# A change to a kernel

A Trainium2 kernel in Tile. Each change is traced through the code before it is run; then its result is given, and at the end why.

## The inputs

From the reference program:

~~~python
D_MODEL = 1024
BATCH = 1
SEQ = 1024
DEPTH = 2
GRID_W = 64
CTX_LEN = 256
HD = 64
D_A = D_MODEL // 2
D_B = D_MODEL - D_A
H_A = D_A // (2 * HD)
H_B = D_B // HD
QBLK = 128
WIN_R = 8
WIN_C = 16
ROPE_THETA = 10000.0
D_RNN = D_MODEL
N_RG_BLOCKS = 8
RG_BW = D_RNN // N_RG_BLOCKS
RG_C = 8.0
CONV_RNN = 4
D_FF = ((8 * D_MODEL // 3 + 127) // 128) * 128
CONV_FFN = 3
N_EVEN = (DEPTH + 1) // 2
N_ODD = DEPTH // 2
DEEPNORM_ALPHA = (2 * DEPTH) ** 0.25
DEEPNORM_BETA = (8 * DEPTH) ** -0.25
NORM_EPS = 1e-5
kernel_name = 'hybrid_diffattn_natten_rglru_dit'
_drawn_inputs = setup_inputs
def setup_inputs(seed: int = 0) -> dict:
    key = jax.random.key(seed)
    keys = list(jax.random.split(key, 40))
    f32 = jnp.float32
    def nrm(shape, scale):
        return jax.random.normal(keys.pop(), shape, f32) * scale
    u = jax.random.uniform(keys.pop(), (N_ODD, 2, D_RNN), f32, 0.81, 0.998)
    s = u ** (1.0 / RG_C)
    beta = DEEPNORM_BETA
    return {
        'x': nrm((BATCH, SEQ, D_MODEL), 1.0),
        'c': nrm((BATCH, D_MODEL), 1.0),
        'ctx': nrm((BATCH, CTX_LEN, D_MODEL), 1.0),
        'c_ctx': nrm((D_MODEL,), 1.0),
        'ada_w': nrm((DEPTH, D_MODEL, 6 * D_MODEL), 0.5 * D_MODEL ** -0.5),
        'ada_b': nrm((DEPTH, 6 * D_MODEL), 0.01),
        'ln1_g': 1.0 + nrm((DEPTH, D_MODEL), 0.02),
        'ln1_b': nrm((DEPTH, D_MODEL), 0.02),
        'ln2_g': 1.0 + nrm((DEPTH, D_MODEL), 0.02),
        'ln2_b': nrm((DEPTH, D_MODEL), 0.02),
        'ffn_w_up': nrm((DEPTH, D_MODEL, 2 * D_FF), D_MODEL ** -0.5),
        'ffn_conv_w': nrm((DEPTH, CONV_FFN, 2 * D_FF), CONV_FFN ** -0.5),
        'ffn_conv_b': nrm((DEPTH, 2 * D_FF), 0.01),
        'ffn_w_down': nrm((DEPTH, D_FF, D_MODEL), beta * D_FF ** -0.5),
        'att_w_in': nrm((N_EVEN, D_MODEL, 3 * (D_A + D_B)), D_MODEL ** -0.5),
        'att_w_out': nrm((N_EVEN, D_A + D_B, D_MODEL), beta * (D_A + D_B) ** -0.5),
        'diff_lq1': nrm((N_EVEN, HD), 0.1),
        'diff_lk1': nrm((N_EVEN, HD), 0.1),
        'diff_lq2': nrm((N_EVEN, HD), 0.1),
        'diff_lk2': nrm((N_EVEN, HD), 0.1),
        'diff_subln_g': 1.0 + nrm((N_EVEN, 2 * HD), 0.02),
        'na_rpb': nrm((N_EVEN, H_B, 2 * WIN_R - 1, 2 * WIN_C - 1), 0.02),
        'rnn_w_in': nrm((N_ODD, D_MODEL, 2 * D_RNN), D_MODEL ** -0.5),
        'rnn_conv_w': nrm((N_ODD, CONV_RNN, D_RNN), CONV_RNN ** -0.5),
        'rnn_conv_b': nrm((N_ODD, D_RNN), 0.01),
        'rg_a_param': jnp.log(s) - jnp.log1p(-s),
        'rg_wa': nrm((N_ODD, 2, N_RG_BLOCKS, RG_BW, RG_BW), RG_BW ** -0.5),
        'rg_ba': nrm((N_ODD, 2, N_RG_BLOCKS, RG_BW), 0.01),
        'rg_wx': nrm((N_ODD, 2, N_RG_BLOCKS, RG_BW, RG_BW), RG_BW ** -0.5),
        'rg_bx': nrm((N_ODD, 2, N_RG_BLOCKS, RG_BW), 0.01),
        'rnn_w_out': nrm((N_ODD, D_RNN, D_MODEL), beta * D_RNN ** -0.5),
    }
def setup_inputs(seed=0):
    import zlib
    import numpy as np
    out = dict(_drawn_inputs(seed))
    spreads = {}
    factors = {'ctx': 3.754,
     'ada_b': 5.01,
     'ffn_conv_b': 34.593,
     'diff_lq1': 8.0,
     'diff_lk1': 8.0,
     'diff_lq2': 8.0,
     'diff_lk2': 8.0,
     'diff_subln_g': 52.436,
     'na_rpb': 64.0,
     'rnn_conv_b': 8.0,
     'rg_ba': 64.0,
     'rg_bx': 64.0}
    for name, (base, spread) in spreads.items():
        noise = np.random.default_rng([zlib.crc32(name.encode()), seed]).standard_normal(out[name].shape)
        drawn = base * np.exp(spread * noise) if base else spread * noise
        out[name] = jnp.asarray(drawn.astype(out[name].dtype))
    for name, factor in factors.items():
        out[name] = (out[name] * factor).astype(out[name].dtype)
    return out
~~~

## The kernel

This version passes the check below. Parts that the changes do not touch are left out, as marked.

~~~python
# ... lines 1 to 4 stand in the diff
import concourse.tile as tile
from concourse import mybir
F32 = mybir.dt.float32
F32R = mybir.dt.float32r
AF = mybir.ActivationFunctionType
ALU = mybir.AluOpType
AX = mybir.AxisListType
PSUM = bass.MemoryType.PSUM
DRAM = bass.MemoryType.DRAM
P = 128
D = 1024
KD = D // P
TL = 1024
TC = 256
T = TL + TC
NT = T // P
NTL = TL // P
GW = 64
DFF = 2816
KF = DFF // P
# ... lines 25 to 32 left out
FINISH = "PPPPMMDD"
# ... lines 34 to 37 left out
C_END = C_RG + 48
class Kernel:
    def __init__(self, nc, tc, es, a):
        self.nc, self.tc, self.a, self.es = nc, tc, a, es
# ... lines 42 to 45 left out
        self.const = self.pool(es, "const", 1)
        self.ring = self.pool(es, "ring", 3)
        self.aring = None
        d = es.enter_context(tc.tile_pool(name="dram", bufs=1, space=DRAM))
        self.qk_s = [d.tile([P, T], F32, name=f"qk_s{i}", tag=f"qk_s{i}") for i in range(16)]
        self.v_s = d.tile([NT, P, D], F32, name="v_s", tag="v_s")
        self.att_s = d.tile([KD, P, T], F32, name="att_s", tag="att_s")
        self.g_s = d.tile([KF, P, T], F32, name="g_s", tag="g_s")
        self.x_s = [d.tile([NT, P, D], F32, name=f"x_s{i}", tag=f"x_s{i}") for i in range(3)]
        self.gate_s = d.tile([2, 2, KD, 2, P], F32, name="gate_s", tag="gate_s")
        self.r_s = d.tile([KD, P, TL], F32, name="r_s", tag="r_s")
    def pool(self, es, name, bufs, space=bass.MemoryType.SB, **kw):
        return es.enter_context(self.tc.tile_pool(name=name, bufs=bufs, space=space,
                                                  reuse_waits="tile", **kw))
# ... lines 60 to 65 left out
    def in_turn(self, key, first, last=None):
# ... lines 67 to 72 left out
    def split(self, raw, h, l, sub=None):
        self.cast = self.nc.scalar.copy(h, raw)
        (sub or self.nc.vector).tensor_sub(l, raw, h.bitcast(F32))
    def load_split(self, pool, src, shape, tag, rbufs, bufs, sub=None, cast=None):
        raw = pool.tile(shape, F32, name=tag + "r", tag=tag + "r", bufs=rbufs)
# ... lines 78 to 97 left out
    def setup(self):
# ... lines 99 to 103 left out
        self.s4 = c.tile([P, KD, 4], F32R, name="s4")
# ... lines 105 to 109 left out
        self.cv = c.tile([P, C_END], F32, name="cv")
# ... lines 111 to 134 left out
    def fold(self, i, l_ln, ln, l_mod, sh, sc, n=2):
# ... lines 136 to 139 left out
        A, B = self.modA[i][:, :, :n], self.modB[i][:, :, :n]
# ... lines 141 to 143 left out
    def ada(self, pool, jobs, b):
        nc = self.nc
        nr = max(2 if l == 0 or part < 2 else 1 for l, part in jobs)
        rows = pool.tile([P, nr, D], F32, name="c_rows")
        self.ld(rows, self.a["c_rows"][:nr].unsqueeze(0).to_broadcast([P, nr, D]))
        nc.scalar.activation(rows, rows, AF.Silu)
        bias = pool.tile([P, 2, 6, KD], F32, name="ada_b")
        self.ld(bias, self.a["ada_b"])
        for l, part in jobs:
            n = 2 if l == 0 or part < 2 else 1
            assert n <= nr
            sums = pool.tile([P, KD, 2], F32, name="sums", tag="sums", bufs=2)
            for k in range(KD):
                w = self.ring.tile([P, D], F32, name="wr", tag="wr")
                self.ld(w, self.a["ada_w"][l, part, k])
                for s in range(n):
                    out = w if s == n - 1 else self.banks(b, w=D)
                    nc.vector.scalar_tensor_tensor(out, w, 1.0, rows[:, s], op0=ALU.mult, op1=ALU.mult,
                                                   accum_out=sums[:, k, s:s + 1])
                if k < KD - 1:
                    yield
            nc.vector.scalar_tensor_tensor(
                self.modc[l][:, part, :, :n], sums[:, :, :n], 1.0 if part in (1, 4) else 0.0,
                bias[:, l, part].unsqueeze(2).to_broadcast([P, KD, n]), op0=ALU.add, op1=ALU.add)
            if part in (2, 5):
                row = (pool.tile([KD, 2, P], F32, name="row", tag="row") if n == 2 else
                       self.ln.tile([P, 512], F32, name="m", tag="m", bufs=2)[:KD, :2 * P].rearrange(
                           "k (s c) -> k s c", s=2))
                ps = self.bank()[:KD, :n * P]
                for s in range(n):
                    nc.tensor.transpose(ps[:, s * P:(s + 1) * P], self.modc[l][:, part, :, s], self.ident)
                nc.scalar.copy(row[:, :n], ps.rearrange("k (s c) -> k s c", s=n))
                self.st(self.gate_s[l, part // 3, :, :n], row[:, :n])
            yield
    def rows_to_channels(self, pool, ps, bias, dsts):
        nc = self.nc
        rows = pool.tile([5, 512], F32, name="ada_rows", tag="ada_rows", bufs=2)
        self.ld(rows[4:5], bias)
        nc.scalar.copy(rows[0:4], ps[0:4])
        pc = self.bank()
        for j in range(4):
            i = nc.tensor.matmul(pc[:, 2 * j:2 * j + 2], rows[:, j * P:(j + 1) * P],
# ... lines 186 to 189 left out
        for i, (dst, part) in enumerate(dsts):
            dst, src = dst.rearrange("p a b -> p (a b)"), pc[:, i * n:(i + 1) * n]
            if part in (1, 4):
# ... lines 193 to 195 left out
    def alloc_h(self, es, **kw):
        pool = self.pool(es, "h", 1, **kw)
        self.hh = pool.tile([P, KD, T], F32R, name="hh")
        self.hl = pool.tile([P, KD, T], F32R, name="hl")
    def alloc_q(self, es, ctx):
        pool = self.pool(es, "hq", 1, side="right")
        two = lambda name, w=(KD // 2, 512): tuple(pool.tile([P, *w], F32R, name=name + i) for i in "hl")
        self.q = {n: two(n) for n in ("b11", "b21", "b22")}
        self.hc = two("hc", (KD, TC)) if ctx else None
        self.es12 = ExitStack()
        p12 = self.pool(self.es12, "m12", 1, side="right")
        self.m12 = [p12.tile([P, 512], F32, name=f"m12{k}", tag=f"m12{k}") for k in range(KD // 2)]
    def modulate_q(self, ys, t0, fold):
        nc = self.nc
        half, s = t0 // 4, int(t0 >= NTL)
        n, c0 = len(ys) * P, t0 % 4 * P
        A, B = self.modA[fold], self.modB[fold]
        for k in range(KD):
            pt = self.bank()
            for i, y in enumerate(ys):
                nc.tensor.transpose(pt[:, i * P:(i + 1) * P], y[:, k * P:(k + 1) * P], self.ident)
            raw = half == 1 and k < KD // 2
            m = (self.m12[k][:, c0:c0 + n] if raw else
                 self.ln.tile([P, 512], F32, name="m", tag="m", bufs=2)[:, :n])
            nc.scalar.activation(m, pt[:, :n], AF.Identity, scale=A[:, k, s:s + 1], bias=B[:, k, s:s + 1])
            if not raw:
                q = (self.hc if s else self.q["b22" if half else "b21" if k >= KD // 2 else "b11"])
                h, l = (i[:, k if s else k % (KD // 2), c0:c0 + n] for i in q)
# ... lines 224 to 262 stand in the diff
            self.mm3(out, (w[0][:, k], w[1][:, k]),
                     (self.hh[:, k, c0:c0 + cn], self.hl[:, k, c0:c0 + cn]), k == 0, k == KD - 1)
            next(more, None)
    def qkv(self, esa):
        nc, a = self.nc, self.a
        with ExitStack() as es:
            pool = self.pool(es, "qkv", 1)
            hh, hl, m = self.hh, self.hl, self.modc[0]
            self.spare((7,))
            with ExitStack() as es1:
                vp = self.pool(es1, "vproj", 1)
                wv = []
                def w_v(half, k):
                    raw = self.ring.tile([P, 512], F32, name="wvr", tag="wr")
                    h = vp.tile([P, 512], F32R, name="wvh", tag=f"wvh{k}")
                    lo = vp.tile([P, 512], F32R, name="wvl", tag=f"wvl{k}")
                    self.ld(raw, a["w_v"][half, k])
                    self.split(raw, h, lo, nc.gpsimd)
                    wv.append((h, lo))
                def v_part(half, t, ps, ks):
                    sl = slice(t * P, (t + 1) * P)
                    for k in ks:
                        self.mm3(ps, (hh[:, k, sl], hl[:, k, sl]), wv[8 * half + k], k == 0,
                                 k == KD - 1)
                    if k == KD - 1:
                        v = vp.tile([P, 512], F32, name="v", tag="v", bufs=2)
                        nc.scalar.copy(v, ps)
                        self.st(self.v_s[t, :, half * 512:half * 512 + 512], v)
                self.ld_key, self.pe_key = "start", "start_pe"
                for q in range(4):
                    rows = self.banks(7)
                    for c in range(4):
                        raw = self.sets[0].tile([P, 2, 512], F32, name="ada_raw",
                                                tag=("kh0", "kh1", "kl0", "kl1", "v")[(4 * q + c) % 5])
                        w = [self.ring.tile([P, 2, 512], F32R, name="w" + i, tag="wq", bufs=6)
                             for i in "hl"]
                        self.ld(raw, a["ada0"][q, :, 2 * c:2 * c + 2])
                        n = 2 if q == 0 and c in (0, 3) else 1
                        for i in range(n):
                            sl = slice(i * 2 // n, (i + 1) * 2 // n)
                            self.split(raw[:, sl], w[0][:, sl], w[1][:, sl],
                                       nc.gpsimd if q and c % 2 == 0 else nc.vector)
                        for k, j in itertools.product(range(2), range(2)):
                            self.in_turn("start_pe", nc.tensor.matmul(
                                rows[0:4], self.s4[:, 2 * c + k], w[j][:, k],
                                start=c + k + j == 0, stop=c * k * j == 3))
                    if q:
                        for t in range(3):
                            v_part(0, t, self.banks(t), (2 * q - 1,))
                    self.rows_to_channels(pool, rows, a["ada0_b"][q:q + 1],
# ... lines 313 to 316 left out
                    for k in (2 * q, 2 * q + 1):
# ... lines 318 to 320 left out
                        for t0, tn in CHUNKS if k % 2 == 0 else ((0, TL), (TL, TC)):
                            t1, s = t0 + tn, int(t0 >= TL)
# ... lines 323 to 343 left out
            with ExitStack() as es1:
                qp = self.pool(es1, "qkproj", 1)
                more = self.ada(qp, [(0, p) for p in (2, 3, 4, 5)] + [(1, 0), (1, 1)], 0)
# ... lines 347 to 383 left out
    def heads(self, n, out, sub=None):
# ... lines 385 to 387 left out
        parts = []
        v = pool.tile([P, NT, P], F32, name="v", tag="v")
        out.append((parts, v))
        for m in range(2):
            rows = slice(m * 64, m * 64 + 64)
# ... lines 393 to 430 left out
    def attention(self):
        with ExitStack() as es:
# ... lines 433 to 435 left out
            units = [(d, h, b) for h in range(4) for b in range(NTL + 1)]
# ... lines 437 to 439 left out
            steps = [self.first] + [o.unit(*u) for o, *u in units[1:]]
# ... lines 441 to 448 left out
            def f(i, n=1):
                if due and due[0][0] <= i:
                    for _ in range(n):
                        if next(due[0][1], 0) == 0:
                            due.pop(0)
                            break
            for i in range(nd):
                last = i == nd - 1
# ... lines 457 to 501 left out
    def gates(self, pool, l, which, n):
        out = []
        for s in range(n):
            g = pool.tile([P, D], F32, name=f"g{s}")
            src = self.gate_s[l, which, :, s].unsqueeze(0)
            self.ld(g.rearrange("p (k c) -> p k c", k=KD), src.to_broadcast([P, KD, P]))
            out.append(g)
        return out
    def ln_vecs(self, pool, l, which):
        out = []
        for i in range(2):
            t_ = pool.tile([P, D], F32, name=f"lnv{i}")
            self.bcast_row(t_, self.a["lnv"][l * 4 + which * 2 + i:l * 4 + which * 2 + i + 1])
            out.append(t_)
        return out
    def ln_tile(self, pool, y, x, last):
        nc = self.nc
        s4 = pool.tile([P, 4], F32, name="s4", tag="s4", bufs=4)
        sm, nm, sq, rs = (s4[:, i:i + 1] for i in range(4))
# ... lines 521 to 525 left out
        if not last:
# ... lines 527 to 529 left out
    def modulate(self, ys, t0, fold):
        nc = self.nc
        s = 0 if t0 < NTL else 1
        n = len(ys) * P
        A, B = self.modA[fold], self.modB[fold]
        sl = slice(t0 * P, t0 * P + n)
        for k in range(KD):
# ... lines 537 to 539 left out
            m = self.ln.tile([P, 512], F32, name="m", tag="m", bufs=2)
            nc.scalar.activation(m[:, :n], pt[:, :n], AF.Identity, scale=A[:, k, s:s + 1],
                                 bias=B[:, k, s:s + 1])
            nc.vector.tensor_copy(self.hh[:, k, sl], m[:, :n])
            nc.vector.tensor_sub(self.hl[:, k, sl], m[:, :n], self.hh[:, k, sl].bitcast(F32))
            yield
    def spare(self, which):
        which = itertools.cycle(which)
        self.bank = lambda: self.banks(next(which))
    def banks(self, i, n=1, w=None):
        return self.pb[:, i * 512:i * 512 + (w or n * 512)]
    def proj_ln(self, src, w, nk, l, which, nt, x_in, x_out, nx, fold, sizes, more=(), held={},
                begun=None, early=False, quarters=False):
        nc = self.nc
        left = []
        with ExitStack() as es:
# ... lines 556 to 561 stand in the diff
                group, units = units[:size], units[size:]
                t0, t1 = group[0][0], group[-1][0] + 1
                n = (t1 - t0) * P
                acc = [self.banks(i) for i in range(size)]
                self.spare(range(min(size, 7), 8))
                steps = 0
                ready = []
                before = self.chain(left)
                self.pe_key = "pj_first" if which == 0 and (l == 0 or t0 == 0) else None
                for k in range(nk):
                    if k == nk - 1:
# ... lines 573 to 581 stand in the diff
                    if tail and t0 == 0:
                        ah, al = self.hh[:, k, :512], self.hl[:, k, :512]
                    else:
                        hl = (self.sets[0].tile([P, T], F32R, name="a", tag=("qs0", "kh0", "kl0")[k % 3])
                              if first else
                              self.aring.tile([P, T], F32R, name="a", tag=f"a{next(self.aslot)}"))
                        ah, al = hl[:, 0:512], hl[:, 512:1024]
                    if t0 == 0 and k in held:
                        ar = held[k]
                    else:
                        ar = (self.sets[0].tile([P, 512], F32, name="ar", tag=("qr", "kr", "v")[k % 3])
                              if first else
                              self.aring.tile([P, 512], F32, name="ar", tag="ar", bufs=3))
                        self.ld(ar[:, :n], src[k, :, t0 * P:t1 * P])
                    self.split(ar[:, :n], ah[:, :n], al[:, :n])
                    ready.append((k, ah, al, wh, wl))
                    if not units and nk - keep <= k < nk - 1:
                        continue
                    work = [(u, r) for r in ready for u in range(size)]
                    if len(ready) > 1:
                        work = [(u, r) for u in range(size) for r in ready]
                        self.pe_key = f"pj{l}{which}"
                    ready = []
                    for u, (kk, ah, al, wh, wl) in work:
                        if steps % 2 and steps > 1:
                            next(more, None)
                        t, half = group[u]
                        ts = slice((t - t0) * P, (t - t0 + 1) * P)
                        hs = slice(half * 512, half * 512 + 512)
                        self.mm3(acc[u], (ah[:, ts], al[:, ts]), (wh[:, hs], wl[:, hs]),
                                 kk == 0, kk == nk - 1)
                        steps += 1
                        if steps >= 8 and steps % 4 == 0:
                            next(before, None)
                self.pe_key = None
                for _ in before:
                    pass
                if begun and t0 == 0:
                    begun()
                full = [t for t, half in group if half == 1]
                last = lambda t: fold is None and FINISH[t] in "DM"
                sums = {}
                def norm(t):
                    x = pool.tile([P, D], F32, name="x", tag="x", bufs=3)
# ... lines 626 to 631 stand in the diff
                        nm, rs = sums[t]
                        for hs in halves:
                            nc.vector.scalar_tensor_tensor(y[:, hs], y[:, hs], nm, gb[0][:, hs],
                                                           op0=ALU.add, op1=ALU.mult)
                        if FINISH[t] == "M":
                            for hs in halves:
                                nc.scalar.mul(y[:, hs], y[:, hs], rs)
                                nc.gpsimd.tensor_add(y[:, hs], y[:, hs], gb[1][:, hs])
                            self.st(x_out[t], y)
                            return
                        for hs in halves:
                            nc.vector.scalar_tensor_tensor(y[:, hs], y[:, hs], rs, gb[1][:, hs],
                                                           op0=ALU.mult, op1=ALU.add)
                            self.st(x_out[t][:, hs], y[:, hs])
                        return
                    xn = pool.tile([P, D], F32, name="xn", tag="xn", bufs=2)
                    nc.gpsimd.tensor_mul(xn, y, gb[0])
                    nc.gpsimd.tensor_add(xn, xn, gb[1])
                    self.st(x_out[t], xn)
                for (t, half), o in zip(group, acc):
                    hs = slice(half * 512, half * 512 + 512)
                    if half == 0:
                        ys[t] = self.ln.tile([P, T], F32, name="y", tag=f"y{t % 5}")[:, :D]
                    nc.vector.tensor_mul(ys[t][:, hs], o, gt[t >= NTL][:, hs])
                    if half == 1 and not units:
                        norm(t)
# ... lines 658 to 668 stand in the diff
                if quarters:
                    for q in range(3):
# ... lines 671 to 682 stand in the diff
            for _ in left[0]:
                yield
            left.pop(0)
    def conv(self, c, u, cvw):
        nc, n = self.nc, u.shape[-1]
        nc.scalar.activation(c, u, AF.Identity, scale=cvw[:, 1:2], bias=cvw[:, 3:4])
        nc.vector.scalar_tensor_tensor(c[:, 1:], u[:, :n - 1], cvw[:, 0:1], c[:, 1:],
# ... lines 690 to 696 stand in the diff
            r = self.ring.tile([P, KD, P], F32, name="wr", tag="wr")
            self.ld(r, self.a["w_up"][l, part * KF + j])
            raw.append(r)
        yield
        (a11, a12), (a21, a22) = ((r[:, :half], r[:, half:]) for r in raw)
        def parts(x, sub):
            i = next(self.wslot)
            w = (self.ring.tile([P, 2, half, P], F32R, name="wq", tag="wq", bufs=6) if i < 6 else
                 self.aring.tile([P, T], F32R, name="aq", tag=f"a{i - 6}")[:, :D].rearrange(
                     "p (i k c) -> p i k c", i=2, k=half))
            self.split(x, w[:, 0], w[:, 1], sub)
            return w
        def tmp():
# ... lines 710 to 761 stand in the diff
                return t_
# ... lines 763 to 768 stand in the diff
                if i == "p1":
                    small[j, 1] = copy(A)
                elif i == "p2":
# ... lines 772 to 799 stand in the diff
                    self.st(self.g_s[j, :, :n], g[:, :n])
                    del made[j], making[j]
            for at, (j, i) in enumerate(seq):
                for jj, ii in seq[at:at + self.AHEAD]:
                    make(jj, wants(ii))
                A, B, C = (self.banks(3 * (j % 2) + b) for b in range(3))
                X = self.banks(6 + j % 2)
                w = made[j]
                self.pe_key = "up" if at < 4 else None
# ... lines 809 to 814 stand in the diff
                        p = w[("a11", "a12") [k // half] if i == "cg" else ("a21", "a22")[k // half]]
                        self.mm3(o, (p[:, 0, k % half], p[:, 1, k % half]),
# ... lines 817 to 832 stand in the diff
    def rnn(self, left):
        nc, a = self.nc, self.a
        left = self.chain(left)
        es = ExitStack()
        pool = self.pool(es, "rnn", 1)
        ap = self.cv[:, C_RG:C_RG + 16]
        t16 = lambda n: pool.tile([P, 16], F32, name=n)
        z, e, s, q, ac, cf, pcf = (t16(n) for n in ("z", "e", "s", "q", "ac", "cf", "pcf"))
# ... lines 841 to 856 left out
        big = lambda tag, bufs=1, w=T, dt=F32: pool.tile([P, w], dt, name=tag, tag=tag, bufs=bufs)
        px, py, pg = self.banks(0, w=T), self.banks(3, w=TL), self.banks(5, w=T)
# ... lines 859 to 861 left out
        def lane(i, n):
            j = {0: 0, 1: 1, 4: 2}.get(i)
            if j is not None and n % 2:
                return self.aring.tile([P, T], F32, name="lane", tag=f"a{j}")
            return self.ln.tile([P, T], F32, name="lane", tag=f"y{i}")
        def dve(ins):
            self.in_turn("rnn_dve", ins)
        def gelu(n):
            yg = lane(4, n)[:, :TL]
            turn(yg, py, AF.Gelu_apprx_tanh)
            return yg
        def gates(n, g, xs, x, yg):
            sg = [lane(i, n) for i in range(4)]
            tm = [big("tm", 2) for _ in range(2)]
            for i in range(4):
# ... lines 877 to 881 left out
                turn(sg[i], pg, AF.Sigmoid, bias=self.cv[:, col:col + 1])
# ... lines 883 to 925 left out
        more = iter(())
        held = {}
        self.pe_key = "rnn_pe"
        for n in range(KD):
# ... lines 930 to 937 left out
            else:
                next(more)
                for c0, cn in CHUNKS:
                    self.block(px[:, c0:c0 + cn], wx, c0, cn, between(more, c0 < TL, c0 == 0))
            rc = self.cv[:, C_RC + n * 5:C_RC + n * 5 + 5]
            xh, xl = big("xh", 1, T, F32R), big("xl", 1, T, F32R)
            x = big("x", 2)
            next(more, None)
            spans = (0, TL), (TL, T)
            for t0, t1 in spans:
                turn(x[:, t0:t1], px[:, t0:t1], AF.Identity, scale=rc[:, 2:3], bias=rc[:, 4:5])
            for t0, t1 in spans:
                for tap, sh in ((0, -2), (1, -1), (3, 1)):
                    lo, hi = max(t0, t0 - sh), min(t1, t1 - sh)
# ... lines 952 to 954 left out
            next(more, None)
# ... lines 956 to 960 left out
            for _ in more:
                pass
            raw = self.aring.tile([P, 512], F32, name="ar", tag="ar", bufs=3)
            g = [pool.tile([P, 4, P], F32R, name=f"wg{i}", tag=f"wg{i}") for i in range(2)]
            self.ld(raw, a["w_rg"][n].rearrange("p a b -> p (a b)"))
            self.split(raw.rearrange("p (a b) -> p a b", a=4), g[0], g[1], nc.gpsimd)
            more = gates(n, g, (xh, xl), x, gelu(n) if n == KD - 1 else None)
        self.pe_key = None
        def rest():
            with es:
                yield from more
        return rest(), held
    def run(self):
        a = self.a
        self.setup()
        esa = ExitStack()
        self.pb = self.pool(esa, "banks", 1, PSUM).tile([P, 8 * 512], F32, name="pb")
        es0 = ExitStack()
        self.sets = [self.pool(es0, "set0", 1, side="right")]
        with ExitStack() as es:
            with ExitStack() as es1:
                self.alloc_h(es1)
                self.qkv(es)
            self.sets.append(self.pool(es, "set1", 1))
            self.attention()
        self.aring = self.pool(esa, "aring", 1)
        self.aslot = itertools.cycle(range(3))
        self.wslot = itertools.cycle(range(9))
        self.ln = self.pool(esa, "ln", 1)
        esh = ExitStack()
# ... lines 991 to 999 stand in the diff
        es1 = ExitStack()
        self.alloc_h(es1, side="right")
        left = self.proj_ln(self.g_s, a["w_dn"][0], KF, 0, 1, NT, self.x_s[0], self.x_s[1], NTL, 1,
                            (6, 7, 7))
        more, held = self.rnn(left)
# ... lines 1005 to 1013 stand in the diff
class DiffAttention:
    def __init__(self, kn):
        self.kn = kn
        self.heads, self.outs = [], {}
        for _ in kn.heads(0, self.heads, kn.nc.vector):
            pass
        self.next = iter(())
    def ahead(self, h, b):
# ... lines 1022 to 1025 left out
        elif 1 < b < NTL:
            next(self.next, None)
    def unit(self, h, b):
        kn, nc = self.kn, self.kn.nc
        parts, v = self.heads[h]
        nt, n, nk, k0 = (1, T, NT, 0) if b < NTL else (2, TC, 2, NTL)
        small = lambda name, w: kn.pool_p.tile([P, w], F32, name=name, tag=name, bufs=4)
        nm, ss, rr, cf = small("nm", 4), small("ss", 4), small("rr", 4), small("cf", 2)
        ps, p = [], []
        for m in range(2):
            ps.append(kn.banks(3 * m, w=n * nt))
            if b < NTL:
                for c0, cn in CHUNKS:
                    kn.scores(ps[m][:, c0:c0 + cn], parts[m], b * P, c0, cn)
            else:
                for t in range(2):
                    kn.scores(ps[m][:, t * TC:(t + 1) * TC], parts[m], TL + t * P, TL, TC)
            kn.dve(nc.vector.tensor_reduce(
                nm[:, m * nt:(m + 1) * nt], ps[m].rearrange("p (t k) -> p t k", t=nt),
                axis=AX.X, op=ALU.max, negate=True))
            yield
        for m in range(2):
            p.append(kn.room()[:, :n * nt])
            for t in range(nt):
                j, sl = m * nt + t, slice(t * n, (t + 1) * n)
                kn.act(p[m][:, sl], ps[m][:, sl], AF.Exp, bias=nm[:, j:j + 1],
                       accum_out=ss[:, j:j + 1])
            if m == 1:
                kn.dve(nc.vector.reciprocal(rr[:, :2 * nt], ss[:, :2 * nt]))
                kn.dve(nc.vector.scalar_tensor_tensor(
                    cf[:, :nt], ss[:, :nt], kn.nlam, rr[:, nt:2 * nt], op0=ALU.mult, op1=ALU.mult))
            yield
        for c0, c1 in ((0, 512), (512, T)) if b < NTL else ((0, TC), (TC, 2 * TC)):
# ... lines 1059 to 1061 left out
            yield
# ... lines 1063 to 1091 left out
        pl, r = nc.gpsimd, rs[:, :nt]
        kn.pl(pl.tensor_scalar(r, r, 1.0 / P, EPS, op0=ALU.mult, op1=ALU.add))
        kn.pl(pl.tensor_tensor(r, r, kn.mhalf.to_broadcast([P, nt]), op=ALU.pow))
# ... lines 1095 to 1098 left out
class NatAttention:
# ... lines 1100 to 1105 left out
        self.slot, self.pair = 0, 4
        self.first = self.tables(0)
    def tables(self, pr):
        nc = self.kn.nc
        bt, bi = self.bias[pr] = [], []
        for m in range(2):
# ... lines 1112 to 1115 left out
            pl = self.kn.pl
# ... lines 1117 to 1133 left out
    def unit(self, pr, j, m):
        kn, nc, pool = self.kn, self.kn.nc, self.pool
        parts, v = self.heads[4 + pr]
        bt, bi = self.bias[pr]
        ps = kn.banks(self.slot, 2)
        self.slot = 2 - self.slot
# ... lines 1140 to 1201 left out
        seq = [(k, P, r0 // 2 + k) for k in range(4)] + [(4 + k, P, NTL + k) for k in range(2)]
# ... lines 1203 to 1219 left out
    lat, ctx = f["x"][0], f["ctx"][0]
# ... lines 1221 to 1245 left out
    ln = np.stack([np.stack([f["ln1_g"][l], f["ln1_b"][l], f["ln2_g"][l], f["ln2_b"][l]])
                   for l in range(2)])
# ... lines 1248 to 1261 left out
    up = low[:, :, np.maximum(np.arange(15) - 1, 0)]
# ... lines 1263 to 1271 left out
    t_ = np.arange(TL)
# ... lines 1273 to 1295 left out
~~~

## The check

Each version is built for the chip and then run in the instruction-level simulator with its race detector on. The run must end, and the outputs must be finite and agree with the reference within bounds. A version can fail by a data race, a semaphore race, a deadlock, NaN or inf, wrong values, a read of memory that it has not written, or a refusal by the build. The simulator fills memory that was never written with NaN and refuses most reads of bytes that still belong to an earlier tile. Tile gives a tile its slot at its first write; tiles of one tag take their slots in the order in which the code first writes them, while other ready work may be reordered; a deadlock over slots is found when the kernel is built.

## Change 1, to the kernel above

~~~diff
--- before.py
+++ after.py
@@ -1,4 +1,5 @@
 import itertools
+from functools import partial
 from contextlib import ExitStack
 import numpy as np
 import concourse.bass as bass
@@ -224,39 +225,53 @@
                 nc.vector.tensor_copy(h, m)
                 nc.vector.tensor_sub(l, m, h.bitcast(F32))
             yield
-    def sums(self):
-        nc = self.nc
+    def sums(self, es):
+        nc, K = self.nc, range(KD // 2)
         f = lambda ap: ap.bitcast(F32)
-        names = ("t1", "t2", "t3", "t4")
-        for n in names:
-            self.q[n] = ([], [])
-        tmp = lambda: self.aring.tile([P, 512], F32, name="tq", tag="ar", bufs=3)
-        for k in range(KD // 2):
-            last = k == KD // 2 - 1
-            (h11, l11), (h21, l21), (h22, l22) = ((i[:, k] for i in self.q[n]) for n in ("b11", "b21", "b22"))
-            t1, t2, t4 = tmp(), tmp(), tmp()
-            t3 = (self.ln.tile([P, 512], F32, name="m", tag="m", bufs=2) if last else self.m12[k])
-            nc.vector.tensor_add(t1, f(h11), f(l11))
-            nc.vector.tensor_sub(t1, self.m12[k], t1)
-            nc.gpsimd.tensor_add(t2, f(h22), f(l22))
-            nc.gpsimd.tensor_sub(t3, t2, self.m12[k])
-            if last:
-                self.es12.close()
-                self.pool_q2 = self.pool(self.es_q, "hq2", 1, side="right")
-            yield
-            for n, t in zip(names, (t1, t2, t3, t4)):
-                pool = self.pool_q2 if last and n in ("t3", "t4") else self.pool_q
-                o = pool.tile([P, 2, 512], F32R, name=n, tag=f"{n}{k}")
-                if n == "t2":
-                    nc.vector.tensor_sub(t2, t2, t1)
-                if n == "t4":
-                    nc.gpsimd.tensor_add(t4, f(h21), f(l21))
-                    nc.gpsimd.tensor_sub(t4, t4, t2)
-                self.split(t, o[:, 0], o[:, 1], nc.vector if n in ("t1", "t2") else nc.gpsimd)
-                for i in range(2):
-                    self.q[n][i].append(o[:, i])
-                if n != "t1":
-                    yield
+        part = lambda n, k: tuple(f(i[:, k]) for i in self.q[n])
+        es_t = ExitStack()
+        pool = self.pool(es, "hq1", 1)
+        tiles = {(n, k): pool.tile([P, 2, 512], F32R, name=n, tag=f"{n}{k}")
+                 for n in ("t1", "t2", "t3", "t4") for k in K if n != "t4" or k < 2}
+        pool_t = self.pool(es_t, "tq", 1)
+        tmp = lambda: pool_t.tile([P, 512], F32, name="tq", tag="tq", bufs=2)
+        def parts(n, k, t, sub):
+            o = tiles[n, k]
+            self.split(t, o[:, 0], o[:, 1], sub)
+        def t2(k):
+            t, (h, l) = tmp(), part("b11", k)
+            nc.vector.tensor_add(t, self.m12[k], h)
+            nc.vector.tensor_add(t, t, l)
+            parts("t2", k, t, nc.vector)
+            return t
+        def t4(k, t):
+            h, l = part("b21", k)
+            nc.vector.tensor_sub(t, h, t)
+            nc.vector.tensor_add(t, t, l)
+            parts("t4", k, t, nc.gpsimd if k % 2 else nc.vector)
+        for k in K:
+            t, (h, l) = tmp(), part("b11", k)
+            nc.vector.tensor_sub(t, self.m12[k], h)
+            nc.vector.tensor_sub(t, t, l)
+            parts("t1", k, t, nc.vector)
+            t, (h, l) = self.m12[k], part("b22", k)
+            nc.gpsimd.tensor_sub(t, h, t)
+            nc.gpsimd.tensor_add(t, t, l)
+        ts = [t2(0), t2(1)]
+        for k in K:
+            parts("t3", k, self.m12[k], nc.gpsimd)
+        t4(0, ts[0])
+        ts.append(t2(2))
+        t4(1, ts[1])
+        ts.append(t2(3))
+        self.es12.close()
+        pool = self.pool(es, "hq2", 1, side="right")
+        for k in (2, 3):
+            tiles["t4", k] = pool.tile([P, 2, 512], F32R, name="t4", tag=f"t4{k}")
+            t4(k, ts[k])
+        es_t.close()
+        for n in ("t1", "t2", "t3", "t4"):
+            self.q[n] = tuple([tiles[n, k][:, i] for k in K] for i in range(2))
     def block(self, out, w, c0, cn, more=()):
         more = iter(more)
         for k in range(KD):
@@ -556,6 +571,7 @@
             tail, more = more, iter(more)
             units = [(t, half) for t in range(nt) for half in range(2)]
             pool = gt = gb = None
+            es_rows = ExitStack()
             ys, late = {}, []
             keep = KEEP_LAST if fold is None else KEEP
             for size in sizes:
@@ -573,9 +589,10 @@
                         for _ in more:
                             pass
                     if gt is None and k == (nk - 1 if tail else 0):
-                        pool = self.pool(es, "pj", 1)
+                        pool = self.pool(es_rows, "pj", 1)
                         gt = self.gates(pool, l, which, 1 + (nt > NTL))
-                        gb = self.ln_vecs(pool, l, which)
+                        if fold is None:
+                            gb = self.ln_vecs(pool, l, which)
                     wh, wl = self.weight(w[k], (P, D), nc.vector if k % 2 else nc.gpsimd,
                                          nc.vector if k % 2 == 0 else None)
                     first = early and t0 == 0
@@ -626,6 +643,8 @@
                     self.ld(x, x_in[t])
                     sums[t] = self.ln_tile(pool, ys[t], x, last(t))
                 def rows(t):
+                    nonlocal gb
+                    gb = gb or self.ln_vecs(pool, l, which)
                     y = ys[t]
                     if last(t):
                         halves = [slice(i * 512, i * 512 + 512) for i in range(2)]
@@ -658,11 +677,16 @@
                 if units:
                     for t in full:
                         norm(t)
-                for t in late:
-                    rows(t)
+                if not quarters:
+                    for t in late:
+                        rows(t)
                 for t in full:
                     if t < nx:
-                        if fold is not None and len(units) == sizes[-1] and t + 5 >= nt:
+                        if quarters and not units:
+                            late.append(partial(rows, t))
+                        elif quarters:
+                            rows(t)
+                        elif fold is not None and len(units) == sizes[-1] and t + 5 >= nt:
                             late.append(t)
                         else:
                             rows(t)
@@ -671,12 +695,17 @@
                         part = [t for t in full if t // 4 == q]
                         if part:
                             left.append(self.modulate_q([ys[t] for t in part], part[0], fold))
-                        if NTL - 1 in part:
-                            left.append(self.sums())
                 elif fold is not None:
                     for part in ([t for t in full if t < NTL], [t for t in full if t >= NTL]):
                         if part:
                             left.append(self.modulate([ys[t] for t in part], part[0], fold))
+            def rest():
+                for f in late:
+                    f()
+                es_rows.close()
+            if quarters:
+                return left, rest
+            es_rows.close()
         return left
     def chain(self, left):
         while left:
@@ -690,7 +719,7 @@
                                        op0=ALU.mult, op1=ALU.add)
         nc.vector.scalar_tensor_tensor(c[:, :n - 1], u[:, 1:], cvw[:, 2:3], c[:, :n - 1],
                                        op0=ALU.mult, op1=ALU.add)
-    def quarters(self, j, l, ctx):
+    def quarters(self, j, l, order):
         nc, half = self.nc, KD // 2
         raw = []
         for part in range(2):
@@ -710,52 +739,49 @@
             return self.aring.tile([P, 512], F32, name="sq", tag="ar", bufs=3).rearrange(
                 "p (k c) -> p k c", k=half)
         pl, dve = nc.gpsimd, nc.vector
-        yield "a11", parts(a11, dve)
-        yield "a12", parts(a12, dve)
-        s1, s2 = tmp(), tmp()
-        pl.tensor_add(s1, a21, a22)
-        pl.tensor_sub(s2, s1, a11)
-        yield "s2", parts(s2, pl)
-        yield "s1", parts(s1, pl)
-        s3 = tmp()
-        pl.tensor_sub(s3, a11, a21)
-        yield "s3", parts(s3, pl)
-        s4 = tmp()
-        pl.tensor_sub(s4, a12, s2)
-        yield "s4", parts(s4, pl)
-        yield "a22", parts(a22, dve)
-        if ctx:
-            yield "a21", parts(a21, dve)
+        have = {"a11": a11, "a12": a12, "a21": a21, "a22": a22}
+        made = {"s1": ("a21", "a22", pl.tensor_add), "s2": ("s1", "a11", pl.tensor_sub),
+                "s3": ("a11", "a21", pl.tensor_sub), "s4": ("a12", "s2", pl.tensor_sub)}
+        def get(n):
+            if n not in have:
+                x, y, op = made[n]
+                x, y = get(x), get(y)
+                have[n] = tmp()
+                op(have[n], x, y)
+            return have[n]
+        for n in order:
+            yield n, parts(get(n), dve if n[0] == "a" else pl)
     SEVEN = {"p1": ("a11", "b11"), "p2": ("a12", "b21"), "p6": ("s2", "t2"), "p5": ("s1", "t1"),
              "p7": ("s3", "t3"), "p3": ("s4", "b22"), "p4": ("a22", "t4")}
     AHEAD = 4
-    def ffn_up(self, l, nt, left, jobs=()):
+    def ffn_up(self, l, nt, left, rows, lanes, jobs=()):
         nc, a = self.nc, self.a
         ctx, n = nt > NTL, nt * P
         left = self.chain(left)
         half = KD // 2
-        steps = [("p1",), ("p2",)] + [("cg",)] * ctx + [(p,) for p in ("p6", "p5", "p7", "p3", "p4")]
-        steps = [i[0] for i in steps + [("cv",)] * ctx]
-        seq = [(0, i) for i in steps[:2]] + [(1, i) for i in steps[:2]]
-        seq += [(j, i) for j in range(KF) for i in (steps if j > 1 else steps[2:])]
+        cg, cv = (["cg"], ["cv"]) if ctx else ([], [])
+        early = [(j, i) for j in range(2) for i in ("p1", "p2")]
+        seq = early + [(j, "p3") for j in range(2)] + [(j, i) for j in range(2) for i in cg]
+        seq += [(j, i) for j in range(2) for i in ["p5", "p6", "p7", "p4"] + cv]
+        seq += [(j, i) for j in range(2, KF)
+                for i in ["p1", "p2"] + cg + ["p6", "p5", "p7", "p3", "p4"] + cv]
+        end = "cv" if ctx else "p4"
         wants = lambda i: {"cg": ("a11", "a12"), "cv": ("a21", "a22")}.get(i) or self.SEVEN[i][:1]
         with ExitStack() as es:
-            self.es_q = es
-            self.pool_q = self.pool(es, "hq1", 1)
-            pool = self.pool(es, "up", 1)
             self.spare((6, 7))
-            more = self.ada(pool, jobs, 6) if jobs else iter(())
+            more = iter(())
             making, made = {}, {}
             u, c, small = {}, {}, {}
             def make(j, names):
                 if j not in making:
-                    making[j], made[j] = self.quarters(j, l, ctx), {}
+                    order = [w for jj, i in seq if jj == j for w in wants(i)]
+                    making[j], made[j] = self.quarters(j, l, list(dict.fromkeys(order))), {}
                     next(making[j])
                 while not all(i in made[j] for i in names):
                     k, w = next(making[j])
                     made[j][k] = w
             def lane(i):
-                return self.ln.tile([P, T], F32, name="lane", tag=f"y{i}")
+                return self.ln.tile([P, T], F32, name="lane", tag=f"y{lanes[i]}")
             def copy(ps):
                 t_ = self.ln.tile([P, 512], F32, name="m", tag="m", bufs=2)
                 nc.scalar.copy(t_, ps)
@@ -763,6 +789,11 @@
             def chan(j, part):
                 at = C_FC + (l * 44 + part * KF + j) * 4
                 return self.cv[:, at:at + 4]
+            def gate(j):
+                if not ctx:
+                    c[j, 0] = lane(3)
+                self.conv(c[j, 0][:, :TL], u[j, 0][:, :TL], chan(j, 0))
+                nc.scalar.activation(c[j, 0][:, :n], c[j, 0][:, :n], AF.Gelu_apprx_tanh)
             def finish(j, i):
                 A, B, C = (self.banks(3 * (j % 2) + b) for b in range(3))
                 X = self.banks(6 + j % 2)
@@ -772,28 +803,35 @@
                     u[j, 0] = lane(j % 2)
                     nc.vector.tensor_add(u[j, 0][:, :512], B, small.pop((j, 1)))
                 elif i == "cg":
-                    c[j, 0] = lane(3)
-                    self.conv(c[j, 0][:, TL:], X[:, :TC], chan(j, 0))
+                    if j > 1:
+                        c[j, 0] = lane(3)
+                        self.conv(c[j, 0][:, TL:], X[:, :TC], chan(j, 0))
                 elif i == "p6":
                     small[j, 2] = copy(A)
+                    if j < 2:
+                        t_ = small.pop((j, 2))
+                        nc.vector.tensor_add(t_, B, t_)
+                        nc.vector.tensor_add(u[j, 0][:, 512:TL], C, t_)
+                        if ctx:
+                            c[j, 0] = lane(3)
+                            self.conv(c[j, 0][:, TL:], X[:, :TC], chan(j, 0))
+                        gate(j)
                 elif i == "p5":
-                    small[j, 5] = copy(C)
+                    small[j, 5] = copy(B if j < 2 else C)
                 elif i == "p7":
                     u[j, 1] = lane(2)
                     nc.vector.tensor_add(u[j, 1][:, 512:TL], A, small.pop((j, 5)))
                 elif i == "p3":
-                    nc.vector.tensor_add(u[j, 0][:, 512:TL], C, small.pop((j, 2)))
-                    if not ctx:
-                        c[j, 0] = lane(3)
-                    self.conv(c[j, 0][:, :TL], u[j, 0][:, :TL], chan(j, 0))
-                    nc.scalar.activation(c[j, 0][:, :n], c[j, 0][:, :n], AF.Gelu_apprx_tanh)
+                    if j > 1:
+                        nc.vector.tensor_add(u[j, 0][:, 512:TL], C, small.pop((j, 2)))
+                        gate(j)
                 elif i == "p4":
                     nc.scalar.copy(u[j, 1][:, :512], A)
                     c[j, 1] = lane(4)
                     self.conv(c[j, 1][:, :TL], u[j, 1][:, :TL], chan(j, 1))
                 elif i == "cv":
                     self.conv(c[j, 1][:, TL:], X[:, TC:], chan(j, 1))
-                if i == steps[-1]:
+                if i == end:
                     g = u.pop((j, 0))
                     nc.vector.tensor_mul(g[:, :n], c.pop((j, 0))[:, :n], c.pop((j, 1))[:, :n])
                     u.pop((j, 1))
@@ -809,6 +847,11 @@
                 if at == 4:
                     for _ in left:
                         pass
+                    rows()
+                if at == 6:
+                    self.sums(es)
+                    if jobs:
+                        more = self.ada(self.pool(es, "up", 1), jobs, 6)
                 if i in ("cg", "cv"):
                     o = X[:, :TC] if i == "cg" else X[:, TC:]
                     for k in range(KD):
@@ -817,16 +860,19 @@
                                  (self.hc[0][:, k], self.hc[1][:, k]), k == 0, k == KD - 1)
                 else:
                     o = {"p1": A, "p6": A, "p7": A, "p4": A, "p2": B, "p5": C, "p3": C}[i]
+                    if j < 2 and i == "p5":
+                        o = B
                     wn, hn = self.SEVEN[i]
                     p, h = w[wn], self.q[hn]
+                    begins = i in ("p1", "p2", "p5") or j < 2 and i == "p3"
                     for k in range(half):
                         hk = [x[:, k] if hn[0] == "b" else x[k] for x in h]
                         self.mm3(o, (p[:, 0, k], p[:, 1, k]), hk,
-                                 k == 0 and i in ("p1", "p2", "p5"), k == half - 1, skip_group_check=True)
+                                 k == 0 and begins, k == half - 1, skip_group_check=True)
                         if at < 4 and at + k:
                             next(left, None)
                 finish(j, i)
-                if at >= 14 and i not in ("cg", "cv"):
+                if at >= 24 and i not in ("cg", "cv"):
                     next(more, None)
             for _ in more:
                 pass
@@ -991,9 +1037,9 @@
         def begun():
             es0.close()
             self.alloc_q(esh, True)
-        left = self.proj_ln(self.att_s, a["w_ao"], KD, 0, 0, NT, a["x"], self.x_s[0], NT, 0, (5, 5, 5, 5),
+        left, rest = self.proj_ln(self.att_s, a["w_ao"], KD, 0, 0, NT, a["x"], self.x_s[0], NT, 0, (5, 5, 5, 5),
                             begun=begun, early=True, quarters=True)
-        self.ffn_up(0, NT, left, [(1, p) for p in range(2, 6)])
+        self.ffn_up(0, NT, left, rest, (0, 1, 2, 3, 4), [(1, p) for p in range(2, 6)])
         esh.close()
         self.fold(1, 0, 2, 1, 0, 1)
         self.fold(2, 1, 0, 1, 3, 4, 1)
@@ -1005,9 +1051,9 @@
         def begun():
             es1.close()
             self.alloc_q(esh, False)
-        left = self.proj_ln(self.r_s, a["w_ro"], KD, 1, 0, NTL, self.x_s[1], self.x_s[2], NTL, 2,
+        left, rest = self.proj_ln(self.r_s, a["w_ro"], KD, 1, 0, NTL, self.x_s[1], self.x_s[2], NTL, 2,
                             (5, 6, 5), more, held, begun=begun, quarters=True)
-        self.ffn_up(1, NTL, left)
+        self.ffn_up(1, NTL, left, rest, (3, 4, 0, 1, 2))
         esh.close()
         self.proj_ln(self.g_s, a["w_dn"][1], KF, 1, 1, NTL, self.x_s[2], a["out"], NTL, None, (8, 8))
         esa.close()
~~~

### Trace

**Step 1. Hunks in order, no judgement.**
- Imports add `partial`.
- `sums` becomes a plain function. It opens pools hq1 (14 tiles) and tq (bufs=2) on the left and hq2 (2 tiles) on the right, and overwrites `m12[k]` in place.
- `proj_ln`: pool pj moves to `es_rows`. `gb` loads lazily unless `fold is None`. With `quarters`, the last group's `rows` go into `late` as partials, and `(left, rest)` is returned.
- `quarters`: the fixed order becomes an `order` list with lazy `get`. Tags are ring "wr", ring "wq", aring "a0".."a2" and aring "ar" (bufs=3).
- `ffn_up`: new `seq` for j=0 and 1, lane remapping, banks for p5 and p3, `rows()` at step 4, `sums(es)` at step 6, "up" opened after that, `more` from step 24.
- `run`: four calls changed, the first `proj_ln` and the `ffn_up` of each layer.

**Step 2. Arithmetic of `sums`.** The first loop writes t1 = m12 − h11 − l11 = b12 − b11, then sets `m12[k]` to h22 − m12 + l22 = b22 − b12 = t3. `t2` adds b11 to it, giving b22 − b12 + b11, which equals the former b22 − t1. t4 = h21 − t2 + l21, the former formula. The t1 read of `m12[k]` precedes its overwrite in code, so Tile orders the pair.

**Step 3. Slots of tag "tq".** Four t1 tiles come and go. `t2(0)` and `t2(1)` then hold both slots. `t4(0, ts[0])` is the last use of the first and is written before `t2(2)`; `t4(1, ts[1])` precedes `t2(3)`. `t4(2)` and `t4(3)` work in place. No tq tile waits for a later tq tile.

**Step 4. Pool nesting.** On the right, m12 lies above hq and is closed before hq2 opens. On the left, pj closes in `rest()` at step 4, hq1 and tq open at step 6, tq is closed inside `sums`, and "up" opens afterwards. Each close takes the top of its side. hq1 holds 14 × 4 KiB; the old split also put 14 tiles there and two in hq2. The only growth is tq, 4 KiB, closed before "up" opens.

**Step 5. Do the lanes collide with deferred `rows`?** Layer 0 has 20 units in groups of 5. The last group is units 15..19, so full = 7, 8, 9 on tags y2, y3, y4. Steps 0..3 write `lane(j % 2)`, which is y0 and y1. In layer 1 the last group is units 11..15, so full = 5, 6, 7 on y0, y1, y2, and lanes (3, 4, ...) give y3 and y4. The lane choice closes this.

**Step 6. Banks for j=0 and 1.** p1 starts A and p2 starts B; `finish` reads B at p2. p3 starts C through `begins`, and p5 then starts B anew. p6 adds to A, and its copy is summed with B (now p5) and C (p3). p7 adds to A and uses `small[j, 5]`, then p4 adds to A. These are the same sums as before, and C survives until p6 since p5 was moved to B.

**Step 7. The new `seq` (ctx).** Indices 0..3 are (0,p1),(0,p2),(1,p1),(1,p2). Then 4 (0,p3), 5 (1,p3), 6 (0,cg), 7 (1,cg), 8 (0,p5), 9 (0,p6), 10 (0,p7), 11 (0,p4), 12 (0,cv), 13 (1,p5). The deduplicated order for j=0 and 1 is a11, a12, s4, s1, s2, s3, a22, a21. `make` runs over `seq[at:at+4]`, so at 0 both generators start, at 1 s4 of j=0 is made, at 2 s4 of j=1, at 5 s1 of j=0, and at 7 s3 of j=0.

**Step 8. Tag "wr".** `self.ring = self.pool(es, "ring", 3)`, and the raw tiles name no other count, so 3 slots. Starting both generators writes four tiles: r0(j0), r1(j0), r0(j1), r1(j1). The fourth needs one of the first three released. Who frees one?
- r0(j0) holds a11 and a12 of j=0. `"s3": ("a11", "a21", pl.tensor_sub)` reads it, traced at step 7.
- r1(j0) is read by the same s3 and later by the a22 and a21 splits.
- r0(j1) is read by s3 of j=1, later still.

So r1(j1) cannot land before s3 of j=0 has run. A late load alone is harmless, since p1 and p2 of j=1 need only r0(j1).

**Step 9. Tag "ar", three buffers.** `get("s4")` recurses: s4 needs s2, which needs s1. First writes in code order are s1, s2, s4 of j=0 (step 1), then s1, s2, s4 of j=1 (step 2), then s3 of j=0 (step 7). s1 of j=1 is `pl.tensor_add` of a21 and a22, both inside r1(j1). Tiles of one tag are first written in code order, so s3 of j=0 cannot take its slot before s1 of j=1 has been written.

**Step 10. Closing the chain.** s1(j1) waits for r1(j1). r1(j1) waits for a "wr" slot. The earliest release is r0(j0), after s3(j0). s3(j0) waits, by tag order, for s1(j1). This is a cycle.

Could reordering break it? Other ready work may move, but one link is the wait for a slot of the full tag "wr" and the other is same-tag order in "ar". In the old code s3 and s4 of j=0 were both made before s1 of j=1, because the second block of j=1 came after all of j=0; hence four raws on three slots worked there.

Could the slot order of s1 and s2 matter too? j1's s2 is the fifth "ar" tile and needs the slot of s1(j0) or s2(j0), freed by their splits. Those splits go to tags a0 and a1 in layer 0, so no second cycle is needed or claimed.

**Step 11. Remaining places.** `nonlocal gb` binds to the local of `proj_ln`, and `ln_vecs` runs once. pj stays open until `rest` has used it. `weight` and the lines around `load_split` are not printed; a different "wr" count given there is not visible, and the printed count is 3.

**Step 12. Forecast.** Arithmetic, lanes, banks and pools hold on the printed lines. The slot cycle between "wr" (3 slots, four raws) and "ar" (s1 of j=1 ahead of s3 of j=0) lies in the first steps of the first `ffn_up` and does not depend on timing. The build should find it as a deadlock. The remaining doubt is an unseen "wr" count.

Verdict before the run: it deadlocks (chance of passing: 9 in 100).

### Result

The version deadlocked.

~~~text
DeadlockException: Deadlock detected!
Tile wr_8526 (needed by I-8527, InstDMACopy from kernel.py::62) is waiting for a slot of tag 'wr' (without tag= or offset=, a tile's tag is its name) of pool 'ring' (bufs=3); all of that tag's slots are held by wr_8514, wr_8516, wr_8524.
Tile lane_9033 (needed by I-9034, InstActivation from kernel.py::717) is waiting for a slot of tag 'y3' of pool 'ln' (bufs=1); all of that tag's slots are held by lane_8918.
If the tiles on a line above must be live at the same time, raise bufs= for their tag or give some of them another tag.
  line 1337, in kernel: with tile.TileContext(nc, schedule_with_timeline_sim=True) as tc:
~~~

## Trying a fix

Step 10 found this cycle: `wr_8526` is r1 of j=1, and `wr_8514`, `wr_8516`, `wr_8524` are its steps' other three raws. The `y3` line, `lane_9033` behind `lane_8918`, is work stalled behind it. The repair makes s3 of j=0 before s1 of j=1.

~~~diff
--- before.py
+++ after.py
@@ -776,4 +776,6 @@
                 if j not in making:
                     order = [w for jj, i in seq if jj == j for w in wants(i)]
+                    if j == 0:
+                        order[2:2] = ["s2", "s1", "s3"]
                     making[j], made[j] = self.quarters(j, l, list(dict.fromkeys(order))), {}
                     next(making[j])
~~~

The request for s4 of j=0 now first makes and splits s2, s1 and s3, so r0 of j=0 is released and the "ar" slots empty before j=1 asks for three. The parts made by then number 4 + 4 + 1 = 9, exactly the six "wq" slots and three of aring, in either layer. The tight count, and faults in pools or `sums` that the deadlock may have hidden, are the remaining risks; no space is added. Chance of passing: 77 in 100.

The patched version passed the check.

The patched version passed, which confirms the cure under the check; it was not run on a chip. The two added lines fix the cycle itself and keep `seq`. Given up is some lateness: s1, s2 and s3 of j=0 are split before s4, so their parts are held longer. Nine live parts leave no slot spare. A fourth "wr" slot, at 4 KiB, was not tried.

## Why change 1 failed

The rule that decides the case is the stated Tile rule: tiles of one tag are first written in the order of the code, so the order in one tag can put the last reader of a slot of another, full tag behind a write that waits, through its data, for a slot of that full tag. Before change 1 the fixed order in `quarters` and the old `seq` protected these lines, because s3 of j=0 was written before j=1 asked for any sum. The patch restores that order for j=0 alone.

On a chip. The build stops while the instructions are being ordered, so no program exists and nothing reaches a chip.

The trace in hindsight. The forecast was right, and steps 8 to 10 decided it. The result settles the doubt of step 11: the message prints `bufs=3` for "wr" and three holders.

Step 10 limits its remark on a second cycle to layer 0. Layer 1 is worth a count. Layer 0 takes 22 × 8 = 176 parts, which leaves `wslot` at 5 of 9 if nothing in the left-out lines draws on it. The splits of s4 of j=1 and of s1 and s2 of j=0 then all take "wq", in that order. The s2 of j=1 would wait for an "ar" slot that only those later splits free. No run showed this cycle by itself; the patched version has neither order.

The y3 wait was not named in the trace. It fits work stalled behind the cycle, in layer 0, where a convolution activation writes y3.

To carry over. When a change reorders lazily made tiles across two interleaved iterations, list first writes per tag and the last reader of each full slot. Then check, for each tile that waits on a full tag, that the last use of at least one holder can run without that tile, counting at least data, the order of first writes in every tag and any order that the kernel fixes itself.
